# A change to a kernel

A Trainium2 kernel in raw Bass. Each change is traced through the code before it is run; then its result is given, and at the end why.

## The inputs

From the reference program:

~~~python
D_MODEL = 1024
BATCH = 1
SEQ = 1024
DEPTH = 1
DEC_BATCH = 8
DEC_SEQ = 8
PAST_LEN = 4096
PAGE_SIZE = 128
POOL_WIDTH = D_MODEL // 2
POOL_WINDOWS = (2, 4, 8, 16)
N_POOL_GROUPS = len(POOL_WINDOWS)
POOL_GROUP = POOL_WIDTH // N_POOL_GROUPS
POOL_STATE = max(POOL_WINDOWS) - 1
HEAD_DIM = 64
N_HEADS = (D_MODEL // 2) // HEAD_DIM
N_KV_HEADS = 2
GQA_GROUP = N_HEADS // N_KV_HEADS
WINDOW = 128
BLOCK = WINDOW
KV_BUF = min(WINDOW, PAST_LEN)
ATTN_WIDTH = N_HEADS * HEAD_DIM
KV_WIDTH = N_KV_HEADS * HEAD_DIM
ATTN_SCALE = HEAD_DIM ** -0.5
N_BRANCHES = 2
IN_WIDTH = POOL_WIDTH + ATTN_WIDTH + 2 * KV_WIDTH + N_BRANCHES * D_MODEL
SPLITS = (POOL_WIDTH, POOL_WIDTH + ATTN_WIDTH, POOL_WIDTH + ATTN_WIDTH + KV_WIDTH,
          POOL_WIDTH + ATTN_WIDTH + 2 * KV_WIDTH)
D_FF = 2816
CONV_WIDTH = 3
CONV_STATE = CONV_WIDTH - 1
EPS = 1e-6
kernel_name = "hybrid_pool_swa_sink_convffn_step"
_drawn_inputs = setup_inputs
def setup_inputs(seed: int = 0) -> dict:
    key = jax.random.key(seed)
    ks = jax.random.split(key, 20)
    def nrm(k, shape, scale):
        return jax.random.normal(k, shape, jnp.float32) * scale
    return {
        "x_prompt": nrm(ks[0], (BATCH, SEQ, D_MODEL), 1.0),
        "x_sample": nrm(ks[1], (DEC_BATCH, DEC_SEQ, D_MODEL), 1.0),
        "state_pool": nrm(ks[2], (DEPTH, DEC_BATCH, POOL_STATE, POOL_WIDTH), 1.0),
        "cache_k": nrm(ks[3], (DEPTH, DEC_BATCH, KV_BUF, N_KV_HEADS, HEAD_DIM), 1.0),
        "cache_v": nrm(ks[4], (DEPTH, DEC_BATCH, KV_BUF, N_KV_HEADS, HEAD_DIM), 1.0),
        "state_conv": nrm(ks[5], (DEPTH, DEC_BATCH, CONV_STATE, 2 * D_FF), 1.0),
        "g_mix": 1.0 + nrm(ks[6], (DEPTH, D_MODEL), 0.02),
        "w_in": nrm(ks[7], (DEPTH, D_MODEL, IN_WIDTH), D_MODEL ** -0.5),
        "w_pool_grp": nrm(ks[8], (DEPTH, N_POOL_GROUPS, POOL_GROUP, POOL_GROUP), POOL_GROUP ** -0.5),
        "pool_scale": 1.0 + nrm(ks[9], (DEPTH, POOL_WIDTH), 0.02),
        "sinks": nrm(ks[10], (DEPTH, N_HEADS), 0.5),
        "w_branch_pool": nrm(ks[11], (DEPTH, POOL_WIDTH, D_MODEL), POOL_WIDTH ** -0.5),
        "w_branch_attn": nrm(ks[12], (DEPTH, ATTN_WIDTH, D_MODEL), ATTN_WIDTH ** -0.5),
        "w_out": nrm(ks[13], (DEPTH, D_MODEL, D_MODEL), D_MODEL ** -0.5),
        "g_ffn": 1.0 + nrm(ks[14], (DEPTH, D_MODEL), 0.02),
        "w_up": nrm(ks[15], (DEPTH, D_MODEL, 2 * D_FF), D_MODEL ** -0.5),
        "conv_w": nrm(ks[16], (DEPTH, CONV_WIDTH, 2 * D_FF), CONV_WIDTH ** -0.5),
        "conv_b": nrm(ks[17], (DEPTH, 2 * D_FF), 0.01),
        "w_down": nrm(ks[18], (DEPTH, D_FF, D_MODEL), D_FF ** -0.5),
        "g_final": 1.0 + nrm(ks[19], (D_MODEL,), 0.02),
    }
def setup_inputs(seed=0):
    import zlib
    import numpy as np
    out = dict(_drawn_inputs(seed))
    spreads = {}
    factors = {'g_mix': 2.736,
     'pool_scale': 6.08,
     'sinks': 56.119,
     'g_ffn': 7.938,
     'conv_b': 21.942,
     'g_final': 8.091}
    for name, (base, spread) in spreads.items():
        noise = np.random.default_rng([zlib.crc32(name.encode()), seed]).standard_normal(out[name].shape)
        drawn = base * np.exp(spread * noise) if base else spread * noise
        out[name] = __import__('jax').numpy.asarray(drawn.astype(out[name].dtype))
    for name, factor in factors.items():
        out[name] = (out[name] * factor).astype(out[name].dtype)
    return out
~~~

## The kernel

This version passes the check below. Parts that the changes do not touch are left out, as marked.

~~~python
from contextlib import ExitStack
import concourse.bass as bass
from concourse import mybir
F32 = mybir.dt.float32
F32R = mybir.dt.float32r
ALU = mybir.AluOpType
ACT = mybir.ActivationFunctionType
AX = mybir.AxisListType
P = 128
D = 1024
SEQ = 1024
DEC_B, DEC_T = 8, 8
NSAMP = DEC_B * DEC_T
T = SEQ + NSAMP
NP = 364
TP = 3 * NP
KD = D // P
PADS = slice(T, TP)
# ... lines 19 to 21 left out
UEXT = PSTATE + SEQ + DEC_B * (PSTATE + DEC_T)
USAMP = PSTATE + SEQ
# ... lines 24 to 26 left out
NBLK = SEQ // WIN
# ... lines 28 to 34 left out
EXT_P = SPACED + CSTATE
EXT_S = EXT_P + SEQ
EXT = EXT_S + NSAMP
# ... lines 38 to 40 left out
NTILE = 9
TILE_ROWS = [P] * (SEQ // P) + [NSAMP]
# ... lines 43 to 45 left out
FILL_PIECES = [(0, 2 * P, 0, 0), (2 * P, 2 * P, 0, 2 * P), (4 * P, 2 * P, 1, 0), (6 * P, 2 * P + NSAMP, 2, 0)]
# ... lines 47 to 49 left out
CHUNK_OUT = CHUNK_BRANCH + KD
CHUNK_UP = CHUNK_OUT + KD
N_CHUNKS = CHUNK_UP + 2 * NFF
ENTRIES = ([("u", g) for g in range(4)] + [("q", 0), ("q", 1), ("pool", 0), ("q", 2), ("pool", 1), ("q", 3),
           ("v", 0), ("pool", 2), ("k", 0), ("pool", 3)])
FIRST_CHUNK = {"u": 0, "q": N_U, "v": CHUNK_V, "k": CHUNK_K}
FILL_GATE = len(ENTRIES)
FILL_BRANCH = FILL_GATE + 16
FILL_OUT = FILL_BRANCH + 2 * KD
FILL_FFN = FILL_OUT + KD
AUX_CONST, AUX_CONV, AUX_POOL, AUX_KC, AUX_U, AUX_V, AUX_VNEW = range(7)
AUX_K = 8
def aux_scores(s):
    return {0: 7, 1: 15, 2: 22}[s] if isinstance(s, int) and s < 3 else s * 3 + 16
def aux_turn(s):
    return {0: 10, 1: 17}[s] if isinstance(s, int) and s < 2 else s * 3 + 17
def aux_values(s):
# ... lines 67 to 73 stand in the diff
NHALF = 2 * NFF
PRODUCT_OF = {"a11": "p1", "a12": "p2", "s4": "p3", "a22": "p4", "s1": "p5", "s2": "p6", "s3": "p7"}
SLOTS = list(PRODUCT_OF)
def slot_count(x, j):
    if j == 0:
        return ("a11", "s1", "a12", "s2", "s3", "a22", "s4").index(x) + 1
    return 7 * j + ("a11", "s2", "s1", "a12", "s3", "a22", "s4").index(x) + 1
def sum_count(x, j):
    if j == 0:
        return {"s1": 1, "s2": 2, "s3": 3, "s4": 4}[x]
    return 4 * j + {"s1": 1, "s2": 2, "s4": 3, "s3": 4}[x]
T4_FIRST, T4_LAST = 1, 2
T3_LOW = 2
THIRDS = [(0, NP), (NP, NP), (2 * NP, T - 2 * NP)]
SEG = 3 * P
PASSES = [(0, 1, 2), (3, 4, NTILE - 1), (5, 6, 7)]
ORDER = [j for tiles in PASSES for j in tiles]
PASS_AT = [(0, SEG), (SEG, 2 * P), (5 * P, SEG)]
# ... lines 92 to 115 left out
def hybrid_layer(nc, x_prompt, x_sample, state_pool, cache_k, cache_v, state_conv, g_mix, w_in, w_pool_grp,
# ... lines 117 to 131 left out
    y_dram = nc.dram_tensor("y_scratch", [KD, P, T], F32).ap()
    act_dram = nc.dram_tensor("act_scratch", [NFF, P, T], F32).ap()
    gates_dram = nc.dram_tensor("gates_scratch", [16, P, TP], F32).ap()
    cstate_dram = nc.dram_tensor("cstate_scratch", [2 * NFF, CSTATE * DEC_B, P], F32).ap()
    with ExitStack() as ctx:
# ... lines 137 to 161 left out
        at = Place(REG_UP, 16384)
# ... lines 163 to 165 left out
        at = Place(REG_MISC, 22944)
        ident = at("ident", [P, P])
# ... lines 168 to 171 left out
        asamp = at("asamp", [P, NSAMP])
# ... lines 173 to 197 left out
        upack = at("upack", [P, NG, NSAMP])
# ... lines 199 to 208 left out
        at = Place(late_at, 17696)
# ... lines 210 to 218 left out
        at = Place(s12_at, 4096)
        s1_raw = at("s1_raw", [P, KH, P])
        s2_raw = at("s2_raw", [P, KH, P])
        at = Place(REG_DN, 24576)
# ... lines 223 to 226 left out
        xT = at("xT", [P, TP])
# ... lines 228 to 237 left out
        at = Place(REG_H, 16 * ROW)
        h_hi = at("h_hi", [P, KD, TP], F32R)
        h_lo = at("h_lo", [P, KD, TP], F32R)
        at = Place(REG_H, 16 * ROW)
        ao_hi = at("ao_hi", [P, KD, TP], F32R)
        ao_lo = at("ao_lo", [P, KD, TP], F32R)
        at = Place(REG_H, 16 * ROW)
# ... lines 245 to 247 left out
        at = Place(REG_M, 16 * ROW)
        xtok = at("xtok", [P, NTILE, D])
        at = Place(REG_M, 16 * ROW)
# ... lines 251 to 275 left out
        at = Place(REG_M, 16 * ROW)
        mx_hi = at("mx_hi", [P, KD, TP], F32R)
        mx_lo = at("mx_lo", [P, KD, TP], F32R)
        at = Place(REG_M, 16 * ROW)
# ... lines 280 to 299 left out
        at = Place(REG_H, 16 * ROW)
# ... lines 301 to 308 left out
        dw_lo = [Place(d_w[n][1], 4096)(f"dw_lo{n}", [P, D], F32R) for n in range(SLOTS_D)]
        dw_raw = [Place(d_w[n][1], 4096)(f"dw_raw{n}", [P, D]) for n in range(SLOTS_D)]
        da = [Place(d_a[n], 3072)(f"da{n}", [P, 2 * SEG], F32R) for n in range(SLOTS_D)]
        da_raw = [Place(d_a[n] + 1536, 1536)(f"da_raw{n}", [P, SEG]) for n in range(SLOTS_D)]
        convst = Place(REG_DN, 24576)("convst", [P, 6, P])
        at = Place(REG_DN, 24576)
        sum_a = at("sum_a", [P, UEXT])
        sum_b = at("sum_b", [P, UEXT])
        dT = at("dT", [P, TP])
        tmp = Place(REG_DN, 4892)
        kout_p = tmp("kout_p", [P, P])
        kout_s = tmp("kout_s", [P, P])
        gate_st = at("gate_st", [P, 2, TP])
        at = Place(REG_DN, 24576)
        gates = at("gates", [P, 2, 2, TP])
        xcol0 = at("xcol0", [P, NTILE, P])
        xcol = [xcol0, xcol1]
# ... lines 326 to 331 stand in the diff
        gmix_in, const_in, convst_in = sem("gmix_in"), sem("const_in"), sem("convst_in")
        cstate_moved = sem("cstate_moved")
        raw_in = [sem("raw_in0"), sem("raw_in1")]
        wgrp_in = sem("wgrp_in")
        u_out, kv_out = sem("u_out"), sem("kv_out")
        dram_copy = sem("dram_copy")
        gate_out = [sem("gate_out0"), sem("gate_out1")]
        gate_in = [sem("gate_in0"), sem("gate_in1")]
        xcol_in = [sem("xcol_in0"), sem("xcol_in1")]
        xt_full, acc_full, aux_full = sem("xt_full"), sem("acc_full"), sem("aux_full")
        h_read = sem("h_read")
        full = {x: sem(f"{PRODUCT_OF[x]}_full") for x in SLOTS}
        slot_hi = sem("slot_hi")
        lo_done = {x: sem(f"{x}_lo_done") for x in SLOTS}
        sums_done = sem("sums_done")
        p1_copied, v_copied, r_copied = sem("p1_copied"), sem("v_copied"), sem("r_copied")
        c11_done, c12_done, c21_done, c22_done = sem("c11_done"), sem("c12_done"), sem("c21_done"), sem("c22_done")
# ... lines 349 to 352 left out
        mx_read, t23_sub, t4_sub = sem("mx_read"), sem("t23_sub"), sem("t4_sub")
# ... lines 354 to 380 left out
        acc_free = sem("acc_free")
        aux_free = sem("aux_free")
        ao_lo_done, mix_sum, mix_lo_done = sem("ao_lo_done"), sem("mix_sum"), sem("mix_lo_done")
# ... lines 384 to 390 left out
        def samples(t, first, width):
            skip = width - DEC_T
            return t[:, first:first + DEC_B * width].rearrange("p (b w) -> p b w", b=DEC_B)[:, :, skip:width]
# ... lines 394 to 400 left out
        def _(sp):
# ... lines 402 to 455 left out
            sp.dma_start(convst[0:NSAMP, 5, :], cstate_rows[5 * P:5 * P + NSAMP]).then_inc(convst_in, 16)
# ... lines 457 to 461 left out
            for cg in range(4):
                if cg == 0:
                    sp.wait_ge(aux_free, AUX_U + 1)
# ... lines 465 to 468 left out
                if cg == 2:
                    sp.wait_ge(aux_free, AUX_K + 1)
# ... lines 471 to 475 left out
            sp.wait_ge(aux_free, AUX_VNEW + 1)
# ... lines 477 to 497 left out
            sp.wait_ge(gate_out[1], 16 * 8)
            load_gates(1, 1)
            def load_xcol(m, half):
                c = bass.ds(m * P, P)
                sp.dma_start(xcol[half][:, 0:NTILE - 1, :], x_p.rearrange("(j p) d -> p j d", p=P)[:, :, c])\
                    .then_inc(xcol_in[half], 16)
                sp.dma_start(xcol[half][0:NSAMP, NTILE - 1, :], x_s[:, c]).then_inc(xcol_in[half], 16)
            load_xcol(0, 0)
            load_xcol(1, 1)
            for m in range(KD):
                if m < KD - 2:
                    sp.wait_ge(mix_lo_done, m + 1)
                    load_gates(m + 2, m % 2)
                c = CHUNK_BRANCH + m + 4
                if m < 4:
                    load_chunk(c, c % 2, branch_views(m + 4, m % 2))
                else:
# ... lines 515 to 521 stand in the diff
                if m < 4:
                    c = CHUNK_OUT + m + 4
                    load_chunk(c, c % 2, out_views(m + 4, m % 2))
                if m == 4:
                    sp.wait_ge(w_lo, CHUNK_OUT + 7)
                    load_val(0)
                if m == 5:
                    sp.wait_ge(w_lo, CHUNK_OUT + 8)
                    load_gate(0)
            def store_act(j):
                sp.wait_ge(prod_done, j + 1)
                sp.dma_start(act_dram[j][:, 0:SEQ], conv_val[:, SPACED:NCONV]).then_inc(act_out, 16)
                sp.wait_ge(asamp_done, j + 1)
                sp.dma_start(act_dram[j][:, SEQ:T], asamp[:, :]).then_inc(act_out, 16)
            for j in range(NFF):
                if j + 1 < NFF:
                    sp.wait_ge(lo_done["a12"], j + 1)
# ... lines 539 to 561 left out
            def load_row_act(s):
                p, k = s // NFF, s % NFF
                n = s % SLOTS_D
                first, width = PASS_AT[p]
# ... lines 566 to 574 left out
                if p == 1:
                    sp.dma_start(da_raw[n][:, 0:NSAMP], act_dram[k][:, SEQ:T]).then_inc(dw_in[n], 16)
                    sp.dma_start(da_raw[n][:, NSAMP:NSAMP + width], act_dram[k][:, first:first + width])\
                        .then_inc(dw_in[n], 16)
                else:
                    sp.dma_start(da_raw[n][:, :], act_dram[k][:, first:first + width]).then_inc(dw_in[n], 16)
# ... lines 581 to 606 left out
            for s in range(4, STEPS):
# ... lines 608 to 622 left out
                if s == 51:
                    sp.wait_ge(samp_taken, 1)
                    sp.dma_start(y_low[0:NSAMP, :], y_samp[NSAMP:2 * NSAMP, :]).then_inc(samp_moved, 16)
# ... lines 626 to 642 left out
        def _(pe):
            def gemm(s, c, first_k, ks, rhs_hi, rhs_lo, hooks=None, ready=None, read=None, cuts=THIRDS):
                _, w_h, w_l = split_source(c)
                for n, k in enumerate(ks):
                    if ready:
                        ready(k)
                    for q, (w, x) in enumerate(((w_h, rhs_hi), (w_h, rhs_lo), (w_l, rhs_hi))):
                        if hooks and 3 * n + q in hooks:
                            hooks[3 * n + q]()
                        for piece, (first, width) in enumerate(cuts):
                            ins = pe.matmul(PS[:, 3 * s + piece, 0:width], w[:, first_k + n, :],
                                            x[:, k, first:first + width],
                                            start=(n == 0 and q == 0), stop=(n == len(ks) - 1 and q == 2))
                    if read and n < len(ks) - 1:
                        ins.then_inc(read, 1)
                ins.then_inc(acc_full, 1)
            def aux_round(rnd, emit):
                pe.wait_ge(aux_free, rnd)
                emit().then_inc(aux_full, 1)
            def first_fill(c, piece, *quarters, hooks={}):
                first, width, bank, col = FILL_PIECES[piece]
                for k in [2 * n + i for n in quarters for i in range(2)]:
                    if 3 * k in hooks:
                        hooks[3 * k]()
                    for q, (w, x) in enumerate(((up_hi, h_hi), (up_hi, h_lo), (up_lo, h_hi))):
                        ins = pe.matmul(PS[:, 3 * c + bank, col:col + width], w[:, c, k, :], x[:, k, first:first + width],
                                        start=(k == 0 and q == 0), stop=(k == KD - 1 and q == 2))
                return ins
            def turn_tokens(j):
# ... lines 672 to 675 left out
                for k in range(KD):
                    ins = pe.transpose(PS[:, X_PAIR[j][k // 4], (k % 4) * P:(k % 4) * P + rows],
                                       xtok[0:rows, j, k * P:(k + 1) * P], ident[0:rows, 0:rows])
# ... lines 679 to 711 left out
            def turn_consts():
                pe.wait_ge(const_in, 16 * 9)
                nch = 2 * NFF
                for a in range(4):
                    pe.transpose(aux[:, a * nch:(a + 1) * nch], cst[0:nch, a, :], ident[0:nch, 0:nch])
                pe.transpose(aux[:, 4 * nch:4 * nch + KD], cst[0:KD, 4, :], ident[0:KD, 0:KD])
                pe.transpose(aux[:, 4 * nch + KD:4 * nch + KD + NG], cst[0:NG, 5, :], ident[0:NG, 0:NG])
# ... lines 719 to 722 left out
            def turn_conv_states():
                pe.wait_ge(convst_in, 32)
                for n, rows in enumerate([P] * 5 + [NSAMP]):
                    ins = pe.transpose(aux[:, n * P:n * P + rows], convst[0:rows, n, :], ident[0:rows, 0:rows])
                return ins
            def turn_pool_states():
                n = DEC_B * PSTATE
                for g in range(NG):
                    ins = pe.transpose(aux[:, g * P:g * P + n], pst[0:n, g * P:(g + 1) * P], ident[0:n, 0:n])
                return ins
            def turn_cached_k():
                for b in range(DEC_B):
                    ins = pe.transpose(aux[:, b * P:(b + 1) * P], ktok[:, b, :], ident[:, :])
                return ins
            def turn_u():
                pe.wait_ge(proj_done, 4)
                pe.wait_ge(u_packed, 1)
                for g in range(NG):
                    pe.transpose(aux[0:PSTATE, g * P:(g + 1) * P], uext[:, g, SEQ:SEQ + PSTATE], ident[:, :])
                for g in range(NG):
                    ins = pe.transpose(aux[0:NSAMP, 512 + g * P:512 + (g + 1) * P], upack[:, g, :], ident[:, :])
                return ins
            def turn_k():
                pe.wait_ge(proj_done, 13)
                pe.transpose(aux[:, 0:P], kT[:, SEQ:SEQ + WIN], ident[:, :])
                return pe.transpose(aux[0:NSAMP, 512:512 + P], kT[:, WIN + SEQ:WIN + T], ident[:, :])
            def turn_v():
                pe.wait_ge(proj_done, 11)
                for n in range(NBLK):
                    ins = pe.transpose(aux[:, n * P:(n + 1) * P], vT[:, n * P:(n + 1) * P], ident[:, :])
                return ins
            def turn_new_v():
                for b in range(DEC_B):
                    ins = pe.transpose(aux[0:DEC_T, b * P:(b + 1) * P],
                                       vT[:, SEQ + b * DEC_T:SEQ + (b + 1) * DEC_T], ident[:, :])
# ... lines 758 to 761 left out
            for f, (kind, n) in enumerate(ENTRIES):
# ... lines 763 to 777 left out
                hooks = {k: (lambda r=r, e=e: aux_round(r, e)) for k, (r, e) in early.get(f, {}).items()}
# ... lines 779 to 794 left out
            def turn_probs(s):
                def emit():
                    pe.wait_ge(prob_done, s + 1)
                    for b in range(2):
                        for c in range(NQ):
                            ins = pe.transpose(aux[:, (b * NQ + c) * P:(b * NQ + c + 1) * P],
                                               prob[:, c, b * WIN:(b + 1) * WIN], ident[:, :])
# ... lines 802 to 813 left out
            def sample_scores(h):
                def emit():
                    for kv in range(2):
                        v = slice(kv * HD, (kv + 1) * HD)
                        for i in range(4):
# ... lines 819 to 822 left out
                            ins = pe.matmul(aux[rows, kv * 512 + WIN:kv * 512 + SKEYS], q,
                                            kT[v, WIN + SEQ + b * DEC_T:WIN + SEQ + (b + 1) * DEC_T],
# ... lines 825 to 827 left out
            def sample_turn(h):
                def emit():
                    pe.wait_ge(sprob_done, h + 1)
                    for kv in range(2):
                        pe.transpose(aux[:, kv * 512:kv * 512 + P], sprob[:, kv, 0:WIN], ident[:, :])
                        ins = pe.transpose(aux[0:DEC_T, kv * 512 + P:kv * 512 + 2 * P], sprob[:, kv, WIN:SKEYS],
                                           ident[:, :])
# ... lines 835 to 852 left out
            def sample_out(h):
                def emit():
                    return pe.transpose(aux[:, 0:P], sval[:, :], ident[:, :])
                return emit
            def gate_block(n, first, last):
                for kv in range(2):
# ... lines 859 to 863 left out
                    def at_k(k, rnd, emit):
                        before = hooks.get(k)
                        def run():
                            if before:
                                before()
                            aux_round(rnd, emit)
                        hooks[k] = run
                    if first:
# ... lines 872 to 883 left out
                    next_scores = 23 if first else 21
# ... lines 885 to 888 left out
                    gemm(kv, c, 0, range(KD), h_hi, h_lo, hooks, read=h_read if last and kv else None)
            aux_round(aux_scores(0), scores(0, 0))
            gate_block(0, True, False)
            with pe.Fori(0, 6) as i:
                gate_block(i + 1, False, False)
            gate_block(7, False, True)
            def branch(m, half, ready=None):
                c = CHUNK_BRANCH + half
                pe.wait_ge(w_lo, m + (CHUNK_BRANCH + 1))
                if not ready:
                    pe.wait_ge(acc_free, m * 2 - 1)
                gemm(0, c, 0, range(0, 4), ao_hi, ao_lo, ready=ready)
                if ready:
                    pe.wait_ge(proj_done, FILL_BRANCH)
                else:
                    pe.wait_ge(acc_free, m * 2)
                gemm(1, c, 4, range(4, 8), ao_hi, ao_lo, ready=ready)
            pe.wait_ge(proj_done, FILL_BRANCH - 1)
            branch(0, 0, ready=lambda k: pe.wait_ge(ao_lo_done, k + 1))
            branch(1, 1)
# ... lines 909 to 932 stand in the diff
                    for j, rows in enumerate(TILE_ROWS):
                        ins = pe.matmul(aux[0:rows, j:j + 1], sqsum[:, j * P:j * P + rows], ones[:, 0:1],
                                        start=True, stop=True)
                    return ins
                aux_round(AUX_SSQ, emit)
            def spread_rms(part):
                def emit():
                    pe.wait_ge(diag_done, 1)
                    for j in range(NTILE - 1) if part == 0 else [NTILE - 1]:
                        ins = pe.matmul(aux[:, (j % 8) * P:(j % 8) * P + TILE_ROWS[j]], ones[:, :],
                                        diag[:, j, 0:TILE_ROWS[j]], start=True, stop=True)
                    return ins
                aux_round(AUX_RMS + part, emit)
            def b_block(t, row, n):
                return lambda h, k: t[:, row + k, (2 * h + n) * HALF:(2 * h + n + 1) * HALF]
            def t_block(t):
# ... lines 949 to 954 left out
            def product(x, q, bank, start):
# ... lines 956 to 958 left out
                for k in range(KH):
                    for t, (w, f) in enumerate(((s_hi[x], f_hi), (s_hi[x], f_lo), (s_lo[x], f_hi))):
                        ins = pe.matmul(PS[:, bank, 0:HALF], w[:, k, :], f(q % 2, k), start=start and k == 0 and t == 0,
# ... lines 962 to 988 left out
            pe.wait_ge(acc_free, FILL_OUT - FILL_BRANCH + KD - 1)
# ... lines 990 to 992 left out
            pe.wait_ge(acc_free, FILL_OUT - FILL_BRANCH + KD)
# ... lines 994 to 1023 left out
            def half_row(s, j, h):
                n, p = s % SLOTS_D, s // NFF
                col = (j - PASSES[p][0]) * P + (NSAMP if p == 1 else 0)
                top, low = da[n][:, col:col + P], da[n][:, SEG + col:SEG + col + P]
                w = slice(h * DH, (h + 1) * DH)
                for t, (x, r) in enumerate(((top, dw_hi[n]), (low, dw_hi[n]), (top, dw_lo[n]))):
                    ins = pe.matmul(PS[:, banks_of(j)[h], :], x, r[:, w], start=(s % NFF == 0 and t == 0),
# ... lines 1031 to 1035 left out
            def sample_row(s):
                n = s % SLOTS_D
                both, top = da[n][:, SEG - NSAMP:SEG + NSAMP], da[n][:, SEG - NSAMP:SEG]
                for h in range(2):
                    pe.matmul(PS[:, banks_of(NTILE - 1)[h], :], both, dw_hi[n][:, h * DH:(h + 1) * DH],
                              start=(s % NFF == 0), stop=(s % NFF == NFF - 1))
                for h in range(2):
                    ins = pe.matmul(PS[0:NSAMP, banks_of(NTILE - 1)[h], :], top,
# ... lines 1044 to 1047 left out
            def banks_ready(pos):
                if pos == 0:
                    pe.wait_ge(aux_free, AUX_RMS + 2)
# ... lines 1051 to 1061 left out
            def turn_res(j):
# ... lines 1063 to 1069 left out
                for m in range(KD):
                    ins = pe.transpose(PS[0:rows, PAIR[3][m // 4], (m % 4) * P:(m % 4 + 1) * P], yres[:, j % 2, m, 0:rows],
                                       ident[:, :])
                ins.then_inc(turn_full, 1)
            def turn_tails():
# ... lines 1075 to 1078 left out
                pe.transpose(PS[0:height, a, 0:P], tpack2[:, 0:height], ident[:, :])
                for n in range(6):
                    width = min(P, 16 * 2 * NFF - n * P)
                    bank, col = (a, n + 1) if n < 3 else (b, n - 3)
                    ins = pe.transpose(PS[0:width, bank, col * P:(col + 1) * P],
                                       tpack2[:, height + n * P:height + n * P + width], ident[:, :])
# ... lines 1085 to 1108 left out
        def x_banks(j, rows):
            a, b = X_PAIR[j]
            if b == a + 1:
                return [(slice(0, KD), PS[:, a:b + 1, :].rearrange("p b (k t) -> p (b k) t", k=4)[:, :, 0:rows])]
            return [(slice(4 * n, 4 * n + 4), PS[:, bank, :].rearrange("p (k t) -> p k t", k=4)[:, :, 0:rows])
                    for n, bank in enumerate((a, b))]
        def copy_pieces(copy, dst, first, samp, width, s):
            copy(dst[:, first:first + 2 * NP].rearrange("p (a n) -> p a n", a=2), acc[s][:, 0:2, :])
            copy(dst[:, first + 2 * NP:first + SEQ], acc[s][:, 2, 0:SEQ - 2 * NP])
            return copy(samples(dst, samp, width),
                        acc[s][:, 2, SEQ - 2 * NP:T - 2 * NP].rearrange("p (b t) -> p b t", b=DEC_B))
        def copy_first(copy, dst, first, samp, width, s):
            copy(dst[:, first:first + 4 * P], PS[:, 3 * s, :])
            copy(dst[:, first + 4 * P:first + 6 * P], PS[:, 3 * s + 1, 0:2 * P])
            copy(dst[:, first + 6 * P:first + SEQ], PS[:, 3 * s + 2, 0:2 * P])
            return copy(samples(dst, samp, width),
                        PS[:, 3 * s + 2, 2 * P:2 * P + NSAMP].rearrange("p (b t) -> p b t", b=DEC_B))
# ... lines 1126 to 1128 left out
        def _(act):
            def copy(dst, src):
                return act.activation(dst, src, ACT.Copy)
# ... lines 1132 to 1207 left out
            def gate_block(n, first, last):
                for kv in range(2):
                    if first:
# ... lines 1211 to 1217 left out
                    if not first:
# ... lines 1219 to 1230 left out
            act.wait_ge(aux_free, AUX_X)
# ... lines 1232 to 1237 left out
            with act.Fori(0, 4) as i:
                for half in range(2):
                    mix(i * 2 + half, half)
            act.wait_ge(pads_done, 1)
            def split_slot(x, j):
                if x in ("a11", "a12"):
                    act.wait_ge(val_in, 16 * j + 16)
                    k0 = 0 if x == "a11" else KH
                    src = raw[:, 0, k0:k0 + KH]
                elif x == "a22":
                    act.wait_ge(gate_raw_in, 16 * j + 16)
                    src = raw[:, 1, KH:KD]
                else:
                    act.wait_ge(sums_done, sum_count(x, j))
                    src = {"s1": s1_raw, "s2": s2_raw, "s3": s3_raw, "s4": s4_raw}[x][:, :, :]
                if j:
# ... lines 1254 to 1268 stand in the diff
            def squares(m):
                act.wait_ge(acc_free, m + (FILL_OUT - FILL_BRANCH + 1))
                act.wait_ge(sq_added, m)
                act.activation(sq[:, :], xT[:, :], ACT.Square).then_inc(sq_done, 1)
            def b_hi(m):
                act.wait_ge(yg_done, m + 1)
                if m < KH:
                    copy(quarters(yb_hi[:, m, 0:T])[:, :, 0, :], quarters(y[:, m, 0:T])[:, :, 0, :]).then_inc(b1_hi, 1)
                    act.wait_ge(t1_sub, m + 1)
                    copy(quarters(yb_hi[:, m, 0:T])[:, :, 1, :], t1_raw[:, :, m, :]).then_inc(t1_hi, 1)
                else:
                    copy(yb_hi[:, m, 0:T], y[:, m, 0:T]).then_inc(b2_hi, 1)
            def y_part(rows, n):
                return y[:, rows, 0:T].rearrange("p k (h n t) -> p h k n t", h=2, n=2)[:, :, :, n, :]
# ... lines 1283 to 1289 stand in the diff
                squares(m)
                if m < KD - 2:
                    split_hi(m % 2, (m - m % 2) + (CHUNK_OUT + 2))
                    b_hi(m)
            act.wait_ge(acc_full, FILL_OUT + KD - 1)
            split_slot("a11", 0)
            copy_x(KD - 1)
# ... lines 1297 to 1303 stand in the diff
            act.wait_ge(t4_sub, 1)
            act.wait_ge(mx_read, 6)
            copy(t4_hi[:, :, FIRST, :], t4_first[:, :, :, :]).then_inc(t4_hi_done, 1)
            act.wait_ge(acc_full, FILL_OUT + KD)
            split_slot("a12", 0)
            split_slot("s2", 0)
            weighted(KD - 1)
            def take_p1(q):
                act.wait_ge(full["a11"], q + 1)
                if q >= 2:
                    act.wait_ge(c11_done, q - 1)
                copy(p1_copy[:, q % 2, :], PS[:, q % 2, 0:HALF]).then_inc(p1_copied, 1)
            def take_v(q):
                act.wait_ge(full["s2"], q + 1)
                if q >= 2:
                    act.wait_ge(c12_done, q - 1)
                copy(v_copy[:, q % 2, :], PS[:, q % 2, 0:HALF]).then_inc(v_copied, 1)
            def take_r(q):
# ... lines 1322 to 1324 left out
                copy(r_copy[:, :], PS[:, q % 2, 0:HALF]).then_inc(r_copied, 1)
            def take_c21(q):
# ... lines 1327 to 1332 left out
                copy(ext[:, 2 * (j % 2), at_col:at_col + HALF], PS[:, q % 2, 0:HALF]).then_inc(c21_done, 1)
# ... lines 1334 to 1347 left out
            act.wait_ge(aux_free, AUX_SSQ + 1)
# ... lines 1349 to 1357 left out
            act.wait_ge(aux_full, AUX_RMS + 1)
            copy(rms_row[:, 0:SEQ], aux[:, 0:SEQ]).then_inc(aux_free, 1)
            act.wait_ge(aux_full, AUX_RMS + 2)
            copy(rms_row[:, SEQ:T], aux[:, 0:NSAMP]).then_inc(aux_free, 1)
# ... lines 1362 to 1376 left out
            def row_hi(s):
# ... lines 1378 to 1383 left out
                if s // NFF == 1:
                    copy(da[n][:, SEG - NSAMP:SEG], da_raw[n][:, 0:NSAMP])
                    copy(da[n][:, NSAMP:NSAMP + 2 * P], da_raw[n][:, NSAMP:NSAMP + 2 * P]).then_inc(d_hi, 1)
# ... lines 1387 to 1419 left out
            def take_res(j):
                rows = TILE_ROWS[j]
                act.wait_ge(turn_full, j + 1)
                copy(ytok[0:rows, j, 0:DH], PS[0:rows, PAIR[3][0], :])
                copy(ytok[0:rows, j, DH:D], PS[0:rows, PAIR[3][1], :]).then_inc(turn_free, 1)
            def take_tails():
# ... lines 1426 to 1428 left out
                copy(trow[0:height, 0, :], PS[0:height, a, 0:P])
                copy(trow[:, 1:4, :], PS[:, a, P:4 * P].rearrange("p (n f) -> p n f", n=3))
                copy(trow[:, 4:6, :], PS[:, b, 0:2 * P].rearrange("p (n f) -> p n f", n=2))
                copy(trow[0:NSAMP, 6, :], PS[0:NSAMP, b, 2 * P:3 * P]).then_inc(turn_free, 1)
            def take_samples():
                act.wait_ge(y_full, 2 * ORDER.index(NTILE - 1) + 2)
                for h, bank in enumerate(banks_of(NTILE - 1)):
                    ins = copy(y_samp[:, h * DH:(h + 1) * DH], PS[:, bank, :])
# ... lines 1437 to 1451 left out
            def y_root(g):
                tiles = slice(*RMS_GROUPS[g])
                rows = NSAMP if g == 2 else P
# ... lines 1455 to 1484 left out
        def _(dve):
# ... lines 1486 to 1547 left out
            def take(rnd):
                dve.wait_ge(aux_full, rnd + 1)
            def pool_group(g):
# ... lines 1551 to 1562 left out
                link(dve.scalar_tensor_tensor(dT[:, 0:SEQ], src[:, PSTATE:PSTATE + SEQ], 1.0 / w,
                                              u[:, PSTATE:PSTATE + SEQ], ALU.mult, ALU.subtract))
                link(dve.tensor_tensor(dT[:, 0:w - 1], src[:, PSTATE:PSTATE + w - 1], rcount[:, 0:w - 1], ALU.mult))
                link(dve.tensor_tensor(dT[:, 0:w - 1], dT[:, 0:w - 1], u[:, PSTATE:PSTATE + w - 1], ALU.subtract))
                dve.scalar_tensor_tensor(dT[:, SEQ:T].rearrange("p (b t) -> p b t", b=DEC_B),
                                         samples(src, USAMP, PSTATE + DEC_T), 1.0 / w,
                                         samples(u, USAMP, PSTATE + DEC_T), ALU.mult, ALU.subtract).then_inc(d_done, 1)
            for f, (kind, n) in enumerate(ENTRIES):
                if f == 0:
# ... lines 1572 to 1574 left out
                    dve.tensor_copy(sink_s[:, :], aux[:, 768:770]).then_inc(aux_free, 1)
                elif f == 1:
                    take(AUX_CONV)
                    dve.tensor_copy(cstate[:, :, :], aux[:, 0:2 * NFF * 16].rearrange("p (c s) -> p c s", s=16))\
                        .then_inc(aux_free, 1)
                elif f == 2:
# ... lines 1581 to 1585 left out
                    ins.then_inc(aux_free, 1)
                elif f == 3:
                    take(AUX_KC)
                    dve.tensor_copy(kcT[:, :, :], aux[:, :].rearrange("p (b t) -> p b t", b=DEC_B)).then_inc(aux_free, 1)
                elif f == 4:
                    dve.wait_ge(uzero_done, 1)
                    dve.wait_ge(aux_free, AUX_POOL + 1)
                    link(dve.memset(dT[:, PADS], 0.0))
                    pool_group(0)
                elif f == 5:
                    take(AUX_U)
                    dve.tensor_copy(uout_p[0:PSTATE, :], aux[0:PSTATE, 0:POOL_W])
                    dve.tensor_copy(uout_s[0:NSAMP, :], aux[0:NSAMP, 512:1024]).then_inc(aux_free, 1)
                elif f == 12:
                    take(AUX_V)
                    dve.tensor_copy(vtok[:, 1:1 + NBLK, :], aux[:, :].rearrange("p (n d) -> p n d", n=NBLK)).then_inc(aux_free, 1)
                    take(AUX_VNEW)
                    dve.tensor_copy(vnew[0:DEC_T, :, :], aux[0:DEC_T, :].rearrange("p (b d) -> p b d", b=DEC_B))\
                        .then_inc(aux_free, 1)
# ... lines 1605 to 1613 left out
            def score_max(rnd, scores, msk, out, sink, g, done):
                dve.wait_ge(aux_full, rnd + 1)
# ... lines 1616 to 1618 left out
                dve.scalar_tensor_tensor(out, scores, SCALE, msk.unsqueeze(1).to_broadcast([P, g, n]), ALU.mult, ALU.add)\
                    .then_inc(aux_free, 1)
                dve.wait_ge(aux_free, rnd + 1)
# ... lines 1622 to 1630 left out
            def take_new_k():
                take(AUX_K)
                dve.tensor_copy(kout_p[:, :], aux[:, 0:P])
                dve.tensor_copy(kout_s[0:NSAMP, :], aux[0:NSAMP, 512:512 + P]).then_inc(aux_free, 1)
# ... lines 1635 to 1641 left out
            def take_values(n, h):
                dve.wait_ge(aux_full, aux_values(n * 2 + h) + 1)
                dve.tensor_copy(qT[:, 2 * h:2 * h + 2, bass.ds(n * WIN, WIN)],
                                aux[:, 0:2 * P].rearrange("p (c t) -> p c t", c=2)).then_inc(aux_free, 1)
            def take_probs(s):
                dve.wait_ge(aux_full, aux_turn(s) + 1)
                dve.tensor_copy(probT[:, :, :], aux[:, :].rearrange("p (b n) -> p b n", b=2)).then_inc(aux_free, 1)
            def sample_part(h):
# ... lines 1650 to 1660 left out
                dve.tensor_copy(sprob_n[0:DEC_T, :, :], banks[0:DEC_T, :, P:2 * P]).then_inc(aux_free, 1)
                take(r_v)
                dve.tensor_copy(sval[:, :].rearrange("p (v d) -> p v d", v=2), banks[:, :, 0:HD]).then_inc(aux_free, 1)
                take(r_o)
                first = SEQ + 4 * h * DEC_T
                dve.tensor_copy(qT[:, :, first:first + 4 * DEC_T].rearrange("p c (i t) -> p i c t", i=4),
                                aux[:, 0:P].rearrange("p (i c t) -> p i c t", i=4, c=NQ)).then_inc(aux_free, 1)
# ... lines 1668 to 1671 left out
            def gate_block(n, first, last):
                for kv in range(2):
                    if first:
# ... lines 1675 to 1682 left out
                    if not (last and kv):
                        softmax(n * 2 + (kv + 1), (kv + 1) % 2, (mask_first if first and kv == 0 else mask)[:, :])
# ... lines 1685 to 1696 left out
            def mix(m, half):
                dve.wait_ge(gate_in[half], (m - half) * 16 + 32)
                for b in range(2):
                    dve.wait_ge(acc_full, m * 2 + (FILL_BRANCH + b + 1))
                    g = pieces(gates[:, half, b, :])
                    dve.tensor_tensor(g, acc[b], g, ALU.mult).then_inc(acc_free, 1)
                dve.wait_ge(acc_free, m * 2 + 2)
# ... lines 1704 to 1707 left out
                dve.tensor_tensor(mx_lo[:, bass.ds(m, 1), :], gates[:, half, 0:1, :],
                                  mx_hi[:, bass.ds(m, 1), :].bitcast(F32), ALU.subtract).then_inc(mix_lo_done, 1)
# ... lines 1710 to 1712 left out
            def split_slot_lo(x, j):
                dve.wait_ge(slot_hi, slot_count(x, j))
                src = {"a11": raw[:, 0, 0:KH], "a12": raw[:, 0, KH:KD], "a22": raw[:, 1, KH:KD], "s1": s1_raw[:, :, :],
                       "s2": s2_raw[:, :, :], "s3": s3_raw[:, :, :], "s4": s4_raw[:, :, :]}[x]
                dve.tensor_tensor(s_lo[x][:, :, :], src, s_hi[x][:, :, :].bitcast(F32), ALU.subtract).then_inc(lo_done[x], 1)
            def weight_sums_12(j):
                dve.wait_ge(gate_raw_in, 16 * j + 16)
                dve.wait_ge(val_in, 16 * j + 16)
                dve.tensor_tensor(s1_raw[:, :, :], raw[:, 1, 0:KH], raw[:, 1, KH:KD], ALU.add).then_inc(sums_done, 1)
                dve.wait_ge(sums_done, sum_count("s1", j))
                dve.tensor_tensor(s2_raw[:, :, :], s1_raw[:, :, :], raw[:, 0, 0:KH], ALU.subtract).then_inc(sums_done, 1)
            def weight_sum_3(j):
                if j:
                    dve.wait_ge(full["s3"], 2 * j)
                dve.tensor_tensor(s3_raw[:, :, :], raw[:, 0, 0:KH], raw[:, 1, 0:KH], ALU.subtract).then_inc(sums_done, 1)
            def weight_sum_4(j):
# ... lines 1729 to 1735 stand in the diff
                return quarters(t[:, row, 0:T])[:, :, n, :]
            def first_rows(m):
                dve.wait_ge(yg_done, m + 1)
                dve.tensor_tensor(t1_raw[:, :, m, :], y_quarter(y, m, 1), y_quarter(y, m, 0), ALU.subtract)\
                    .then_inc(t1_sub, 1)
                dve.wait_ge(b1_hi, m + 1)
                dve.tensor_tensor(b11_lo[:, :, m, :], y_quarter(y, m, 0), y_quarter(yb_hi, m, 0).bitcast(F32), ALU.subtract)
                dve.wait_ge(t1_hi, m + 1)
                dve.tensor_tensor(t1_lo[:, :, m, :], t1_raw[:, :, m, :], y_quarter(yb_hi, m, 1).bitcast(F32), ALU.subtract)\
                    .then_inc(t1_low, 1)
            def second_differences(m):
                k = m - KH
                dve.wait_ge(yg_done, m + 1)
                link(dve.tensor_tensor(y_quarter(y, k, 1), y_quarter(y, m, 1), y_quarter(y, k, 1), ALU.subtract))
                dve.tensor_tensor(y_quarter(y, k, 0), y_quarter(y, k, 1), y_quarter(y, k, 0), ALU.add).then_inc(t23_sub, 1)
            def b22_lower(m):
# ... lines 1752 to 1754 left out
            def part(t, rows, n):
                return t[:, rows, 0:T].rearrange("p k (h n t) -> p h k n t", h=2, n=2)[:, :, :, n, :]
# ... lines 1757 to 1774 left out
                dve.wait_ge(b2_hi, n)
                dve.tensor_tensor(part(y_lo, rows2, 0), part(y, rows2, 0), part(yb_hi, rows2, 0).bitcast(F32), ALU.subtract)\
                    .then_inc(b21_lo, 1)
            def y_block(t, h, row, n):
                return t[:, row:row + KH, (2 * h + n) * HALF:(2 * h + n + 1) * HALF]
            for m in range(KD - 1):
                project(m)
                if m < KD - 2:
                    split_lo(m % 2, m + (CHUNK_OUT + 3))
                if m < KH:
                    first_rows(m)
                else:
                    second_differences(m)
                    if m < KD - 2:
                        b22_lower(m)
            t4_difference(t4_first[:, :, :, :], FIRST, FIRST2, KH - 1)
# ... lines 1791 to 1797 stand in the diff
            t2_lower(FIRST, 1)
            split_slot_lo("a12", 0)
            second_differences(KD - 1)
            t4_difference(t4_raw[:, :, LAST, :], LAST, LAST2, KH)
            b21_lower(LAST2, KH)
            split_slot_lo("s2", 0)
            t2_lower(LAST, 2)
            t3_lower(0)
            t3_lower(1)
            dve.wait_ge(y_spilled, 16 * KD)
            dve.wait_ge(yg_done, KD)
            dve.wait_ge(sq_done, KD)
            weight_sum_3(0)
            weight_sum_4(0)
            split_slot_lo("s3", 0)
            t4_lower(t4_first[:, :, :, :], FIRST, 1)
            t4_lower(t4_raw[:, :, LAST, :], LAST, 2)
            b22_lower(KD - 1)
            def mean_squares(rnd):
                take(rnd)
                dve.tensor_scalar(ssq[:, 0:NTILE - 1], aux[:, 0:NTILE - 1], 1.0 / D, EPS, ALU.mult, ALU.add)
                dve.tensor_scalar(ssq[0:NSAMP, NTILE - 1:NTILE], aux[0:NSAMP, NTILE - 1:NTILE], 1.0 / D, EPS,
                                  ALU.mult, ALU.add).then_inc(aux_free, 1)
            def columns(q, n):
                first = EXT_P + (2 * (q % 2) + n) * HALF
                return slice(first, first + HALF)
# ... lines 1824 to 1827 left out
            def add_c11(q):
# ... lines 1829 to 1831 left out
                dve.tensor_tensor(ext[:, 2 * (q // 2 % 2) + 1, columns(q, 0)], PS[:, 4 + q % 2, 0:HALF], p1_copy[:, q % 2, :],
                                  ALU.add).then_inc(c11_done, 1)
            def add_c22(q):
# ... lines 1835 to 1837 left out
                dve.tensor_tensor(ext[:, 2 * (q // 2 % 2), columns(q, 1)], PS[:, 2 + q % 2, 0:HALF], r_copy[:, :],
                                  ALU.add).then_inc(c22_done, 1)
            def add_c12(q):
                dve.wait_ge(full["s4"], q + 1)
                wait_tails(q, 1)
                dve.tensor_tensor(ext[:, 2 * (q // 2 % 2) + 1, columns(q, 1)], PS[:, 2 + q % 2, 0:HALF], v_copy[:, q % 2, :],
                                  ALU.add).then_inc(c12_done, 1)
            split_slot_lo("a22", 0)
            mean_squares(AUX_SSQ)
# ... lines 1847 to 1850 left out
            dve.tensor_tensor(diag[:, :, :], ident[:, :].unsqueeze(1).to_broadcast([P, NTILE, P]),
# ... lines 1852 to 1860 left out
            def scale_rows(j, val):
# ... lines 1862 to 1867 left out
                if j == 0:
                    dve.wait_ge(aux_free, AUX_RMS + 2)
                rows = ext[:, 2 * (j % 2) + val, EXT_P:EXT]
                dve.tensor_tensor(rows, rows, rms_row[:, 0:T], ALU.mult).then_inc(scaled, 1)
# ... lines 1872 to 1888 left out
            def row_lo(s):
# ... lines 1890 to 1892 left out
                if s // NFF == 1:
                    dve.tensor_tensor(da[n][:, SEG:SEG + NSAMP], da_raw[n][:, 0:NSAMP],
                                      da[n][:, SEG - NSAMP:SEG].bitcast(F32), ALU.subtract)
                    tiles = slice(NSAMP, NSAMP + 2 * P)
                    dve.tensor_tensor(da[n][:, SEG + NSAMP:SEG + NSAMP + 2 * P], da_raw[n][:, tiles],
# ... lines 1898 to 1947 left out
            def add_y(j, h):
# ... lines 1949 to 1952 left out
                dve.tensor_tensor(ytok[:, j, cols], PS[:, banks_of(j)[h], :], ytok[:, j, cols], ALU.add).then_inc(y_added, 1)
            def add_samples(part):
                y8 = ytok[0:NSAMP, NTILE - 1, :]
                if part == 0:
                    dve.wait_ge(samp_taken, 1)
                    dve.tensor_tensor(y8, y8, y_samp[0:NSAMP, :], ALU.add).then_inc(samp_half, 1)
                else:
                    dve.wait_ge(samp_moved, 16)
                    dve.wait_ge(samp_half, 1)
                    dve.tensor_tensor(y8, y8, y_low[0:NSAMP, :], ALU.add).then_inc(samp_added, 1)
            def y_mean(g):
                tiles = slice(*RMS_GROUPS[g])
                rows = NSAMP if g == 2 else P
# ... lines 1966 to 1970 left out
            def y_inverse(g):
                dve.wait_ge(yroot_done, g + 1)
                inverse_root(NSAMP if g == 2 else P, slice(*RMS_GROUPS[g]))
# ... lines 1974 to 2030 left out
        def _(pool):
# ... lines 2032 to 2036 left out
            pool.memset(ident[:, :], 0.0)
            pool.memset(ssq[:, :], 1.0)
            link(pool.memset(ones[:, :], 1.0))
            select(ident[:, :], ALU.not_equal, 1.0, 0, [[-1, P]], 1).then_inc(const_done, 1)
# ... lines 2041 to 2059 left out
            pool.wait_ge(aux_full, AUX_CONST + 1)
# ... lines 2061 to 2066 left out
            def stage_qk(n, rnd):
                pool.wait_ge(aux_full, rnd + 1)
# ... lines 2069 to 2071 left out
            def stage_v(n, rnd):
                if rnd is not None:
                    pool.wait_ge(aux_full, rnd + 1)
# ... lines 2075 to 2077 left out
            for b in range(DEC_B):
                pool.tensor_copy(qpack[:, b, :, :], qT[:, :, SEQ + b * DEC_T:SEQ + (b + 1) * DEC_T])
# ... lines 2080 to 2082 left out
            pool.wait_ge(aux_free, AUX_V + 1)
# ... lines 2084 to 2089 left out
            pool.wait_ge(mix_lo_done, KD)
            pool.memset(xT[:, PADS], 0.0)
# ... lines 2092 to 2099 left out
            pool.wait_ge(acc_full, FILL_OUT + KD)
# ... lines 2101 to 2132 left out
_OUTS = [(1, SEQ, D), (DEC_B, DEC_T, D), (1, 1, PSTATE, POOL_W), (1, 1, WIN, 2, HD), (1, 1, WIN, 2, HD),
# ... lines 2134 to 2151 left out
~~~

## The check

Each version is built for the chip and then run in the instruction-level simulator with its race detector on. The run must end, and the outputs must be finite and agree with the reference within bounds. A version can fail by a data race, a semaphore race, a deadlock, NaN or inf, wrong values, a read of memory that it has not written, or a refusal by the build. The simulator fills memory that was never written with NaN and refuses most reads of bytes that still belong to an earlier tile. The race detector takes semaphore waits and drains, with what follows from them, as order. Queue order serves between TensorE's matmuls and transposes, except in the row-tile case below; on another engine it does not order a compute instruction's write after an earlier compute instruction's read, whatever the distance. It also counts as data races, when nothing orders them, two engines on one PSUM bank and 32-partition quadrant, reads included; two matmuls from different row tiles of one tiling mode into one bank and quadrant; and two Pool instructions in which different Q7 cores both read or both write the same 16 partitions, the cores being counted from each operand's start partition. A wait on an engine's compute instruction covers its earlier compute instructions. Most reads of SBUF or PSUM bytes last written under another tensor's name are refused, padding included.

## Change 1, to the kernel above

~~~diff
--- before.py
+++ after.py
@@ -67,7 +67,7 @@
     return {0: 11, 1: 18}[s] if isinstance(s, int) and s < 2 else s * 3 + 18
 AUX_SAMPLE = [(9, 12, 13, 14), (16, 19, 20, 21)]
 AUX_X = 3 * 15 + 19
-AUX_SSQ = AUX_X + 2 * KD
+AUX_SSQ = AUX_X + KD
 AUX_RMS = AUX_SSQ + 1
 HALF = 272
 KH = KD // 2
@@ -326,6 +326,7 @@
         PS = ctx.enter_context(nc.psum_tensor("PS", [P, 8, 512], F32))
         acc = [PS[:, 3 * s:3 * s + 3, 0:NP] for s in range(2)]
         aux = PS[:, 6:8, :].rearrange("p b n -> p (b n)")
+        x_samp = PS[:, 5, 512 - NSAMP:512]
         def sem(name):
             return ctx.enter_context(nc.semaphore(name))
         x_in = [sem(f"x_in{j}") for j in range(NTILE)]
@@ -515,7 +516,7 @@
                     load_chunk(c, c % 2, out_views(m - 4, m % 2))
             for m in range(KD):
                 if m < KD - 2:
-                    sp.wait_ge(aux_full, AUX_X + 2 * m + 2)
+                    sp.wait_ge(aux_full, AUX_X + m + 1)
                     load_xcol(m + 2, m % 2)
                 sp.wait_ge(acc_free, FILL_OUT - FILL_BRANCH + m + 1)
                 sp.dma_start(y_dram[m], xT[:, 0:T]).then_inc(y_spilled, 16)
@@ -909,24 +910,20 @@
             with pe.Fori(0, 3) as i:
                 branch(i * 2 + 2, 0)
                 branch(i * 2 + 3, 1)
-            def project(m, half, first, second, ready=None, read=None):
+            def project(m, half, at, ready=None, read=None):
                 pe.wait_ge(w_lo, m + (CHUNK_OUT + 1))
                 pe.wait_ge(acc_free, m + (FILL_OUT - 1) - FILL_BRANCH)
                 def turn_x():
                     pe.wait_ge(xcol_in[half], (m - half) * 16 + 32)
-                    for j in range(NTILE - 2):
-                        ins = pe.transpose(aux[:, j * P:(j + 1) * P], xcol[half][:, j, :], ident[:, :])
-                    return ins
-                def turn_x_last():
-                    pe.transpose(aux[:, 0:P], xcol[half][:, NTILE - 2, :], ident[:, :])
-                    return pe.transpose(aux[:, P:P + NSAMP], xcol[half][0:NSAMP, NTILE - 1, :], ident[0:NSAMP, 0:NSAMP])
+                    for j in range(NTILE - 1):
+                        pe.transpose(aux[:, j * P:(j + 1) * P], xcol[half][:, j, :], ident[:, :])
+                    return pe.transpose(x_samp, xcol[half][0:NSAMP, NTILE - 1, :], ident[0:NSAMP, 0:NSAMP])
                 gemm(half, CHUNK_OUT + half, 0, range(KD), mx_hi, mx_lo,
-                     {first: lambda: aux_round(m * 2 + AUX_X, turn_x),
-                      second: lambda: aux_round(m * 2 + (AUX_X + 1), turn_x_last)}, ready, read)
-            project(0, 0, 12, 18, ready=lambda k: pe.wait_ge(mix_lo_done, k + 1))
+                     {at: lambda: aux_round(m + AUX_X, turn_x)}, ready, read)
+            project(0, 0, 12, ready=lambda k: pe.wait_ge(mix_lo_done, k + 1))
             for m in range(1, KD - 1):
-                project(m, m % 2, 9, 18)
-            project(KD - 1, (KD - 1) % 2, 3, 14, read=mx_read)
+                project(m, m % 2, 9)
+            project(KD - 1, (KD - 1) % 2, 3, read=mx_read)
             def token_squares():
                 def emit():
                     pe.wait_ge(sq_added, KD)
@@ -1254,15 +1251,13 @@
                     act.wait_ge(full[x], 2 * j)
                 copy(s_hi[x][:, :, :], src).then_inc(slot_hi, 1)
             def copy_x(m):
-                act.wait_ge(aux_full, m * 2 + (AUX_X + 1))
+                act.wait_ge(aux_full, m + (AUX_X + 1))
                 if m:
                     act.wait_ge(y_spilled, 16 * m)
                     act.wait_ge(yg_done, m)
                     act.wait_ge(sq_done, m)
-                copy(xT[:, 0:SEQ - P], aux[:, 0:SEQ - P]).then_inc(aux_free, 1)
-            def copy_x_last(m):
-                act.wait_ge(aux_full, m * 2 + (AUX_X + 2))
-                copy(xT[:, SEQ - P:T], aux[:, 0:P + NSAMP]).then_inc(aux_free, 1)
+                copy(xT[:, 0:SEQ], aux[:, 0:SEQ])
+                copy(xT[:, SEQ:T], x_samp).then_inc(aux_free, 1)
             def weighted(m):
                 act.wait_ge(acc_free, m + (FILL_OUT - FILL_BRANCH + 1))
                 act.activation(y[:, m, 0:T], xT[:, 0:T], ACT.Copy, scale=gffn[:, m:m + 1]).then_inc(yg_done, 1)
@@ -1283,7 +1278,6 @@
             FIRST, LAST = slice(0, KH - 1), slice(KH - 1, KH)
             for m in range(KD - 1):
                 copy_x(m)
-                copy_x_last(m)
                 weighted(m)
                 if m == KD - 2:
                     b_hi(m)
@@ -1297,7 +1291,6 @@
             act.wait_ge(t23_sub, KH - 1)
             act.wait_ge(mx_read, 2)
             copy(t2_hi[:, :, FIRST, :], y_part(FIRST, 0)).then_inc(t2_hi_done, 1)
-            copy_x_last(KD - 1)
             act.wait_ge(mx_read, 4)
             copy(t3_hi[:, :, FIRST, :], y_part(FIRST, 1)).then_inc(t3_hi_done, 1)
             split_slot("s1", 0)
@@ -1729,7 +1722,7 @@
                 dve.wait_ge(sums_done, sum_count("s2", j))
                 dve.tensor_tensor(s4_raw[:, :, :], raw[:, 0, KH:KD], s2_raw[:, :, :], ALU.subtract).then_inc(sums_done, 1)
             def project(m):
-                dve.wait_ge(aux_free, m * 2 + (AUX_X + 2))
+                dve.wait_ge(aux_free, m + (AUX_X + 1))
                 dve.wait_ge(acc_full, m + (FILL_OUT + 1))
                 dve.tensor_tensor(pieces(xT[:, :]), acc[m % 2], pieces(xT[:, :]), ALU.add).then_inc(acc_free, 1)
             def y_quarter(t, row, n):
@@ -1791,7 +1784,7 @@
             split_slot_lo("a11", 0)
             b22_lower(KD - 2)
             b21_lower(FIRST2, KH - 1)
-            dve.wait_ge(aux_full, AUX_X + 2 * KD)
+            dve.wait_ge(aux_full, AUX_X + KD)
             weight_sums_12(0)
             split_slot_lo("s1", 0)
             project(KD - 1)
~~~

### Trace

1. The hunks in order.
 - Constants: `AUX_SSQ = AUX_X + KD`, one aux round per output chunk instead of two. `AUX_RMS` follows.
 - PSUM: new view `x_samp = PS[:, 5, 512 - NSAMP:512]`, bank 5, columns 448 to 511.
 - SP: `load_xcol(m + 2, m % 2)` now waits `aux_full >= AUX_X + m + 1`.
 - PE `project`: a single `turn_x`, with eight 128-column transposes into `aux` (banks 6, 7) and one 64-column transpose into `x_samp`. Hooks are at 12 for m=0, 9 for m=1..6, 3 for m=7.
 - ACT `copy_x`: reads `aux[:, 0:SEQ]` and `x_samp`, with one `aux_free` increment.
 - ACT: both calls of `copy_x_last` removed.
 - DVE `project`: waits `aux_free >= m + AUX_X + 1`.
 - DVE: the wait before `weight_sums_12(0)` becomes `AUX_X + KD`.

2. Round arithmetic. AUX_X = 64, KD = 8. Rounds 64 to 71 are the x rounds, AUX_SSQ = 72 and AUX_RMS = 73. `aux_round(m + AUX_X, ...)` waits `aux_free >= 64 + m` and raises `aux_full` to 65 + m. ACT waits for 65 + m and raises `aux_free` to 65 + m. For m=0: 64, 65, 65. For m=4: 68, 69, 69. For m=7: 71, 72, 72, which is what round AUX_SSQ = 72 needs. `mean_squares(AUX_SSQ)` takes at 73. The counts close.

3. `xcol` reuse. SP reloads half m % 2 after `aux_full >= 65 + m`, and that increment sits on the last transpose reading `xcol[half]`. The Trainium skill (TensorE) says matmuls complete in program order, so all nine reads are done. The last reload, m=5, waits for 70 and loads chunk 7. The wait before `weight_sums_12(0)` is 72, the end of round 71, matching the old end of round 79 of the old numbering. This closes.

4. Shapes. Eight transposes fill `aux` columns 0 to 1023, exactly two banks, none crossing a bank. The sample transpose takes 64 rows of `xcol` with a 64 by 64 identity and gives 128 partitions by 64 columns, fp32, inside bank 5. ACT reads `x_samp` as [128, 64] into `xT[:, 1024:1088]`, also 64 wide. ACT may read PSUM. The operands are legal, and the bytes are written before ACT waits on them.

5. Who else uses bank 5? `acc = [PS[:, 3 * s:3 * s + 3, 0:NP] ...]`, so `acc[1]` is banks 3, 4, 5, columns 0 to 363. Columns 448 to 511 do not overlap those bytes. Bank 5 is nevertheless shared on all four quadrants, with odd projections (`gemm(half, ...)` writes `PS[:, 3 * s + piece, 0:width]`, s=1, piece 2 is bank 5, 336 columns wide) and with every DVE read of `acc[1]`. The old target, `aux`, was in banks 6 and 7, outside both accumulators. Each pairing needs an ordering.

6. Question: at m=1, is ACT's read of `x_samp` ordered against PE's matmuls into bank 5? The PE stream is: steps 0 to 8 of the gemm into banks 3, 4, 5; hook 9, the transposes, with `aux_full` to 66 on the last; then steps 9 to 23, each ending with a matmul into `PS[:, 5, 0:336]`. After the hook PE has no wait in this gemm, since `ready` is None and there is no other hook. ACT in `copy_x(1)` waits `aux_full >= 66`, `y_spilled >= 16`, `yg_done >= 1` and `sq_done >= 1`, then runs `copy(xT[:, SEQ:T], x_samp)`. None of these is an event after step 23 of the gemm. So ACT reads bank 5 while PE is free to write bank 5. That is two engines on one bank and quadrant without order. The same holds for m=3, 5. For m=7, ACT runs `copy_x(KD - 1)` after `acc_full >= FILL_OUT + KD - 1`, which covers only gemm 6, so gemm 7 is again unordered.

7. Question: does the even case close? At m=0 the transposes go into bank 5 during a gemm in banks 0 to 2. ACT reads `x_samp` after `aux_full >= 65`. PE proceeds to `project(1, ...)`, waiting only `w_lo` and `acc_free >= 1 + FILL_OUT - 1 - FILL_BRANCH` = 16, which the mixes alone supply (2 per m, 8 of them). Nothing printed there waits for `aux_free` 65 before hook 9, whereas the gemm's steps 0 to 8 write bank 5 first. So ACT's copy for m=0 is also unordered with PE's writes, unless an unseen link through `w_lo` orders it, and those lines are left out.

8. Question: are the transposes ordered against DVE's reads of `acc[1]`? At m=2, PE waits `acc_free >= 17`, which is DVE `project(0)`, and in the hook `aux_free >= 66`, which is ACT's copy for m=1. DVE `project(1)` waits `aux_free >= 66` and `acc_full >= FILL_OUT + 2`, then reads `acc[1]`, bank 5 included, and only then raises `acc_free` to 18. PE does not wait for 18 before hook 9 of m=2. The transpose into bank 5 and that DVE read are unordered. At m=0 the same occurs against `mix(7)`: PE waits `acc_free >= 15` and, by `ready(4)`, `mix_lo_done >= 5`, neither of which covers the second tensor read of `mix(7)`, which raises `acc_free` to 16. This is the earliest exposed pair.

9. Question: does the new transpose disturb the open accumulation of m=1? The gemm opened bank 5 with `start=(n == 0 and q == 0)`; at step 9 the transpose writes in the same bank and quadrants. The Trainium skill (PSUM) says a `first_mm` write clears the written bits of the whole 2 KiB bank in those quadrants, and that a later matmul without it overwrites instead of adding. The printed lines do not show which flag the fp32 `pe.transpose` carries. If it sets `first_mm`, steps 0 to 8 of piece 2 are lost for odd m and tokens from 728 on are wrong. This is a second, numerical fault.

10. Remaining places. `weighted` and `squares` read `xT` after `acc_free`, unchanged. `xT` reuse keeps the waits on `y_spilled`, `yg_done` and `sq_done`. The removed `copy_x_last` had waited only `aux_full`, and the single remaining increment follows both copies on ACT. A wait on an engine's compute instruction covers its earlier compute instructions, so DVE `project` sees both. No cycle appears: the hook of round m needs `copy_x(m - 1)`, which needs DVE `project(m - 2)` and its ACT and SP followers, whose gemm is complete before the hook.

11. Weighing. Counts, shapes and buffers hold. The bank shared with `acc[1]` does not: in step 6 the ACT read and the matmuls of the same gemm have no wait between them on any schedule, and step 8 adds PE against DVE. The check counts accesses of two engines to one bank and 32-partition quadrant as a data race when nothing orders them, disjoint columns included. The fault of step 9 would be seen later than the race. The forecast is a data race on PSUM bank 5.

Verdict before the run: it fails with a data race (chance of passing: 2 in 100).

### Result

The version failed with a data race.

~~~text
PsumBankConflict: PSUM bank conflict (core 0): PE WRITE(PS) and the earlier DVE READ(PS) both use PSUM bank 5, partitions 0-31, and nothing orders them: the earlier instruction is DVE instruction #348 and engine PE is only synchronized with DVE instructions through #347.
Prior Instruction I-11615 : DVE TensorTensor wait:S[acc_full]>=R[DVE_tmp_11612] out=[dt.float32@gates_199_set+3276:[[4368, 128], [1, 1092]]] in=[dt.float32@PS_set+1536:[[4096, 128], [512, 3], [1, 364]], dt.float32@gates_199_set+3276:[[4368, 128], [1, 1092]]] op=AluOpType.mult  update:S[acc_free]++1
Current Instruction I-2991 :  PE Matmult out=[dt.float32@PS_set+3008:[[4096, 128], [1, 64]]] in=[dt.float32@ident_52_set:[[128, 64], [1, 64]], dt.float32@xcol0_200_set+1024:[[1152, 64], [1, 128]]] start_tensor_calc=True stop_tensor_calc=True is_transpose=True tile_size=(64, 128) tile_position=(0, 0)  update:S[aux_full]++1
~~~

## Trying a fix

Step 8 found it: I-2991 is the `x_samp` transpose of m=0 (3008 = 5 * 512 + 448), and #348 is the second read of `mix(7)` in `acc[1]` (PS+1536). Steps 6 and 7 need ACT ordered too; `start_tensor_calc=True` confirms step 9.

~~~diff
--- before.py
+++ after.py
@@ -327,5 +327,5 @@
         acc = [PS[:, 3 * s:3 * s + 3, 0:NP] for s in range(2)]
         aux = PS[:, 6:8, :].rearrange("p b n -> p (b n)")
-        x_samp = PS[:, 5, 512 - NSAMP:512]
+        x_samp = [PS[:, 3 * s + 2, 512 - NSAMP:512] for s in range(2)]
         def sem(name):
             return ctx.enter_context(nc.semaphore(name))
@@ -914,9 +914,10 @@
                 pe.wait_ge(w_lo, m + (CHUNK_OUT + 1))
                 pe.wait_ge(acc_free, m + (FILL_OUT - 1) - FILL_BRANCH)
+                pe.wait_ge(xcol_in[half], (m - half) * 16 + 32)
+                pe.transpose(x_samp[half], xcol[half][0:NSAMP, NTILE - 1, :], ident[0:NSAMP, 0:NSAMP])
                 def turn_x():
-                    pe.wait_ge(xcol_in[half], (m - half) * 16 + 32)
                     for j in range(NTILE - 1):
-                        pe.transpose(aux[:, j * P:(j + 1) * P], xcol[half][:, j, :], ident[:, :])
-                    return pe.transpose(x_samp, xcol[half][0:NSAMP, NTILE - 1, :], ident[0:NSAMP, 0:NSAMP])
+                        ins = pe.transpose(aux[:, j * P:(j + 1) * P], xcol[half][:, j, :], ident[:, :])
+                    return ins
                 gemm(half, CHUNK_OUT + half, 0, range(KD), mx_hi, mx_lo,
                      {at: lambda: aux_round(m + AUX_X, turn_x)}, ready, read)
@@ -1258,5 +1259,6 @@
                     act.wait_ge(sq_done, m)
                 copy(xT[:, 0:SEQ], aux[:, 0:SEQ])
-                copy(xT[:, SEQ:T], x_samp).then_inc(aux_free, 1)
+                act.wait_ge(acc_full, m + (FILL_OUT + 1))
+                copy(xT[:, SEQ:T], x_samp[m % 2]).then_inc(aux_free, 1)
             def weighted(m):
                 act.wait_ge(acc_free, m + (FILL_OUT - FILL_BRANCH + 1))
~~~

The sample transpose now uses its own accumulator's third bank, after the `acc_free` wait and before `start=True`, which clears bits but keeps columns 448 to 511. ACT reads after that gemm; DVE follows by `aux_free`, and the next gemm there by `acc_free`. Counts stay. The new early waits on `xcol_in` and `acc_full` close no cycle in the printed lines. Left-out waits and 64-row transposes beside full matmuls are the remaining risk, a small one. Chance of passing: 86 in 100.

The patched version passed the check.

The run confirms that the patched version passes the check; it was not run on a chip. The patch cures the fault and keeps one aux round per chunk. It gives up ACT's sample copy during the same gemm, and at m=7 holds `t2_hi` and the ACT work after it until gemm 7 ends. "confirms step 9" goes too far: the message confirms the transpose's start flag, at m=0, while no run showed lost sums.

## Why change 1 failed

The rule is the check's own: two engines on one bank and 32-partition quadrant need an order between them, disjoint columns included. Before the change both x turns of a chunk wrote `aux` alone, banks 6 and 7, outside both accumulators, and `aux_round` made each turn wait for the reader of the one before. The Trainium skill (PSUM) says such an overlap in time raises PSUM_COLLISION and can spoil the read, so a chip is at risk too (not run).

The trace in hindsight. The forecast was right. Step 8 decided it with its `mix(7)` case. Steps 5 and 6 are false on one number: "336 columns wide" and `PS[:, 5, 0:336]` should be 360, since T - 2 * NP = 1088 - 728; columns 448 on stay disjoint. Step 9 is false for one trip: "steps 0 to 8 of piece 2 are lost for odd m" holds for m=1, 3, 5, but at m=7 the hook is at 3, so steps 0 to 2. Its doubt about the flag is settled by `start_tensor_calc=True`; the numerical loss itself was not run, and the patched version lacks it because each sample transpose comes before the first matmul of its gemm. The races of steps 6 and 7 were not reported; step 7 left open a link through left-out `w_lo` lines.

To carry over. When an output moves into the spare columns of a PSUM bank that is already in use, check that every two accesses by different engines to that bank and 32-partition quadrant are ordered, whatever the columns. If a TensorE instruction writes the output, check also whether its start flag falls inside an open accumulation group there.
